# Rescheduling the score levels, layer-norm halves and weight-split prefetch across PE, ACT and DVE

A Trainium2 kernel in raw Bass, reviewed for correctness before it was run.

## The reference

~~~python
import jax, jax.numpy as jnp
from jax import lax
import numpy as np
D_MODEL = 1024
BATCH = 1
SEQ = 256
DEPTH = 2
DEC_BATCH = 8
DEC_SEQ = 8
PAST_LEN = 2048
PAGE_SIZE = 128
MIX_WIDTH = D_MODEL
A_WIDTH = MIX_WIDTH // 2
B_WIDTH = MIX_WIDTH - A_WIDTH
CHUNK_A = 128
A_HEADS = 4
A_HEAD_DIM = A_WIDTH // A_HEADS
B_EXPAND = 128
B_HEADS = B_WIDTH // B_EXPAND
B_DK = B_EXPAND
B_DV = B_WIDTH // B_HEADS
B_QK = B_HEADS * B_DK
CHUNK_B = 64
IN_COLS = 2 * A_WIDTH + 2 * B_QK + 2 * B_WIDTH
SPLITS = [A_WIDTH, 2 * A_WIDTH, 2 * A_WIDTH + B_QK, 2 * A_WIDTH + 2 * B_QK, 2 * A_WIDTH + 2 * B_QK + B_WIDTH]
D_FF = 2816
N_EXPERTS = 8
TOP_K = 2
N_DENSE = (DEPTH + 1) // 2
N_MOE = DEPTH // 2
ALPHA = (2.0 * DEPTH) ** 0.25
BETA = (8.0 * DEPTH) ** -0.25
LN_EPS = 1e-5
RMS_EPS = 1e-6
kernel_name = "hymba_gmlp_hgrn2_deepnorm_adaln_moe_step"
def layer_norm(x, w, b):
    xf = x.astype(jnp.float32)
    mu = jnp.mean(xf, -1, keepdims=True)
    var = jnp.mean(jnp.square(xf - mu), -1, keepdims=True)
    return ((xf - mu) * lax.rsqrt(var + LN_EPS) * w.astype(jnp.float32) + b.astype(jnp.float32)).astype(x.dtype)
def chunk_spatial_gate(u, vn, w_s, b_s):
    bsz, t_len = u.shape[:2]
    n_chunks = -(-t_len // CHUNK_A)
    pad = n_chunks * CHUNK_A - t_len
    vp = jnp.pad(vn, ((0, 0), (0, pad), (0, 0), (0, 0))).reshape(bsz, n_chunks, CHUNK_A, A_HEADS, A_HEAD_DIM)
    causal = jnp.tril(jnp.ones((CHUNK_A, CHUNK_A), bool))
    w = jnp.where(causal[None], w_s, 0)
    mixed = jnp.einsum('hts,bcshd->bcthd', w, vp) + b_s.T[None, None, :, :, None]
    mixed = mixed.reshape(bsz, n_chunks * CHUNK_A, A_HEADS, A_HEAD_DIM)[:, :t_len]
    return u * mixed
def hgrn2_chunked(q, k, logf, v, s0):
    bsz, t_len = q.shape[:2]
    c_len = CHUNK_B if t_len >= CHUNK_B else t_len
    n_chunks = -(-t_len // c_len)
    pad = n_chunks * c_len - t_len
    def prep(a):
        a = jnp.pad(a, ((0, 0), (0, pad), (0, 0), (0, 0)))
        return a.reshape(bsz, n_chunks, c_len, a.shape[2], a.shape[3]).transpose(1, 0, 3, 2, 4)
    qc, kc, gc, vc = prep(q), prep(k), prep(logf), prep(v)
    causal = jnp.tril(jnp.ones((c_len, c_len), bool))[:, :, None]
    def step(s, xs):
        qb, kb, gb, vb = xs
        bcum = jnp.cumsum(gb, axis=2)
        diff = bcum[:, :, :, None, :] - bcum[:, :, None, :, :]
        decay = jnp.exp(jnp.where(causal, diff, -jnp.inf))
        scores = jnp.einsum('bhtd,bhsd,bhtsd->bhts', qb, kb, decay)
        o = jnp.einsum('bhts,bhsv->bhtv', scores, vb) + jnp.einsum('bhtd,bhdv->bhtv', qb * jnp.exp(bcum), s)
        blast = bcum[:, :, -1:, :]
        s_new = jnp.exp(blast[:, :, 0, :])[..., None] * s + jnp.einsum('bhsd,bhsv->bhdv', kb * jnp.exp(blast - bcum), vb)
        return s_new, o
    s_fin, o = lax.scan(step, s0, (qc, kc, gc, vc))
    o = o.transpose(1, 0, 3, 2, 4).reshape(bsz, n_chunks * c_len, q.shape[2], v.shape[3])[:, :t_len]
    return o, s_fin
def token_mixer(h, s0, w_in, w_out, a_ln_w, a_ln_b, a_ws, a_bs, lb, b_norm_w):
    bsz, t_len, _ = h.shape
    proj = jnp.einsum('btd,de->bte', h, w_in)
    u, v, q, f, i, g = jnp.split(proj, SPLITS, axis=-1)
    u = jax.nn.gelu(u, approximate=False)
    vn = layer_norm(jax.nn.gelu(v, approximate=False), a_ln_w, a_ln_b)
    a_out = chunk_spatial_gate(u.reshape(bsz, t_len, A_HEADS, A_HEAD_DIM),
                               vn.reshape(bsz, t_len, A_HEADS, A_HEAD_DIM), a_ws, a_bs).reshape(bsz, t_len, A_WIDTH)
    lbh = lb.reshape(B_HEADS, B_DK)
    fg = lbh + (1.0 - lbh) * jax.nn.sigmoid(f.astype(jnp.float32).reshape(bsz, t_len, B_HEADS, B_DK))
    qq = jax.nn.silu(q.astype(jnp.float32)).reshape(bsz, t_len, B_HEADS, B_DK)
    ii = i.astype(jnp.float32).reshape(bsz, t_len, B_HEADS, B_DV)
    o, s_new = hgrn2_chunked(qq, 1.0 - fg, jnp.log(fg), ii, s0.astype(jnp.float32))
    o = o * lax.rsqrt(jnp.mean(o * o, -1, keepdims=True) + RMS_EPS) * b_norm_w.astype(jnp.float32)
    b_out = o.reshape(bsz, t_len, B_WIDTH) * jax.nn.silu(g.astype(jnp.float32))
    mix = jnp.concatenate([a_out, b_out.astype(h.dtype)], axis=-1)
    y = jnp.einsum('bte,ed->btd', mix, w_out)
    start = CHUNK_A * ((t_len - 1) // CHUNK_A)
    return y, s_new.astype(s0.dtype), vn[:, start:]
def swiglu(h, wg, wu, wd):
    return jnp.einsum('btf,fd->btd', jax.nn.silu(jnp.einsum('btd,df->btf', h, wg)) * jnp.einsum('btd,df->btf', h, wu), wd)
def moe_swiglu(h, w_router, e_gate, e_up, e_down):
    probs = jax.nn.softmax(jnp.einsum('btd,de->bte', h, w_router).astype(jnp.float32), axis=-1)
    top_v, top_i = lax.top_k(probs, TOP_K)
    top_v = top_v / jnp.sum(top_v, -1, keepdims=True)
    combine = jnp.sum(jax.nn.one_hot(top_i, N_EXPERTS, dtype=jnp.float32) * top_v[..., None], axis=-2)
    y = jnp.zeros_like(h)
    for e in range(N_EXPERTS):
        y = y + combine[..., e:e + 1].astype(h.dtype) * swiglu(h, e_gate[e], e_up[e], e_down[e])
    return y
def trunk(x, c, s_all, w_ada, b_ada, w_in, w_out, a_ln_w, a_ln_b, a_ws, a_bs, lb_all, b_norm_w,
          ln1_w, ln1_b, ln2_w, ln2_b, w_ff_gate, w_ff_up, w_ff_down, w_router, e_gate, e_up, e_down):
    c_act = jax.nn.silu(c)
    states, vrows = [], []
    for l in range(DEPTH):
        mod = jnp.einsum('bd,de->be', c_act, w_ada[l]) + b_ada[l]
        sh1, sc1, gt1, sh2, sc2, gt2 = [m[:, None, :] for m in jnp.split(mod, 6, axis=-1)]
        h = x * (1.0 + sc1) + sh1
        y, s_new, vn = token_mixer(h, s_all[l], w_in[l], w_out[l], a_ln_w[l], a_ln_b[l], a_ws[l], a_bs[l],
                                   lb_all[l], b_norm_w[l])
        x = layer_norm(ALPHA * x + gt1 * y, ln1_w[l], ln1_b[l])
        h = x * (1.0 + sc2) + sh2
        if l % 2 == 0:
            f_out = swiglu(h, w_ff_gate[l // 2], w_ff_up[l // 2], w_ff_down[l // 2])
        else:
            f_out = moe_swiglu(h, w_router[l // 2], e_gate[l // 2], e_up[l // 2], e_down[l // 2])
        x = layer_norm(ALPHA * x + gt2 * f_out, ln2_w[l], ln2_b[l])
        states.append(s_new)
        vrows.append(vn)
    return x, jnp.stack(states, axis=0), jnp.stack(vrows, axis=0)
def setup_inputs(seed: int = 0) -> dict:
    key = jax.random.key(seed)
    ks = jax.random.split(key, 32)
    def nrm(k, shape, scale):
        return jax.random.normal(k, shape, jnp.float32) * scale
    d = D_MODEL
    gate_offset = jnp.concatenate([jnp.zeros((2 * d,), jnp.float32), jnp.ones((d,), jnp.float32),
                                   jnp.zeros((2 * d,), jnp.float32), jnp.ones((d,), jnp.float32)])
    return {
        'x_prompt': nrm(ks[0], (BATCH, SEQ, d), 1.0),
        'x_sample': nrm(ks[1], (DEC_BATCH, DEC_SEQ, d), 1.0),
        'state_hgrn': nrm(ks[2], (DEPTH, DEC_BATCH, B_HEADS, B_DK, B_DV), 0.5),
        'c_prompt': nrm(ks[3], (BATCH, d), 1.0),
        'c_sample': nrm(ks[4], (DEC_BATCH, d), 1.0),
        'w_ada': nrm(ks[5], (DEPTH, d, 6 * d), 0.2 * d ** -0.5),
        'b_ada': nrm(ks[6], (DEPTH, 6 * d), 0.02) + gate_offset,
        'w_in': nrm(ks[7], (DEPTH, d, IN_COLS), d ** -0.5),
        'w_out': nrm(ks[8], (DEPTH, MIX_WIDTH, d), BETA * MIX_WIDTH ** -0.5),
        'a_ln_w': 1.0 + nrm(ks[9], (DEPTH, A_WIDTH), 0.02),
        'a_ln_b': nrm(ks[10], (DEPTH, A_WIDTH), 0.02),
        'a_ws': nrm(ks[11], (DEPTH, A_HEADS, CHUNK_A, CHUNK_A), CHUNK_A ** -0.5),
        'a_bs': 1.0 + nrm(ks[12], (DEPTH, A_HEADS, CHUNK_A), 0.02),
        'lb_logits': nrm(ks[13], (DEPTH, B_QK), 0.5),
        'b_norm_w': 1.0 + nrm(ks[14], (DEPTH, B_DV), 0.02),
        'ln1_w': 1.0 + nrm(ks[15], (DEPTH, d), 0.02),
        'ln1_b': nrm(ks[16], (DEPTH, d), 0.02),
        'ln2_w': 1.0 + nrm(ks[17], (DEPTH, d), 0.02),
        'ln2_b': nrm(ks[18], (DEPTH, d), 0.02),
        'w_ff_gate': nrm(ks[19], (N_DENSE, d, D_FF), d ** -0.5),
        'w_ff_up': nrm(ks[20], (N_DENSE, d, D_FF), d ** -0.5),
        'w_ff_down': nrm(ks[21], (N_DENSE, D_FF, d), BETA * D_FF ** -0.5),
        'w_router': nrm(ks[22], (N_MOE, d, N_EXPERTS), d ** -0.5),
        'e_gate': nrm(ks[23], (N_MOE, N_EXPERTS, d, D_FF), d ** -0.5),
        'e_up': nrm(ks[24], (N_MOE, N_EXPERTS, d, D_FF), d ** -0.5),
        'e_down': nrm(ks[25], (N_MOE, N_EXPERTS, D_FF, d), BETA * D_FF ** -0.5),
    }
def reference(x_prompt, x_sample, state_hgrn, c_prompt, c_sample, w_ada, b_ada, w_in, w_out, a_ln_w, a_ln_b,
              a_ws, a_bs, lb_logits, b_norm_w, ln1_w, ln1_b, ln2_w, ln2_b, w_ff_gate, w_ff_up, w_ff_down,
              w_router, e_gate, e_up, e_down):
    p = jax.nn.softmax(lb_logits.astype(jnp.float32), axis=0)
    lb_all = jnp.cumsum(p, axis=0) - p[0:1]
    weights = (w_ada, b_ada, w_in, w_out, a_ln_w, a_ln_b, a_ws, a_bs, lb_all, b_norm_w,
               ln1_w, ln1_b, ln2_w, ln2_b, w_ff_gate, w_ff_up, w_ff_down, w_router, e_gate, e_up, e_down)
    s_prompt0 = jnp.zeros((DEPTH, x_prompt.shape[0], B_HEADS, B_DK, B_DV), state_hgrn.dtype)
    y_prompt, state_hgrn_prompt, chunkv_prompt = trunk(x_prompt, c_prompt, s_prompt0, *weights)
    y_sample, state_hgrn_sample, chunkv_sample = trunk(x_sample, c_sample, state_hgrn, *weights)
    return (y_prompt, y_sample, state_hgrn_prompt, state_hgrn_sample, chunkv_prompt, chunkv_sample)
_drawn_inputs = setup_inputs
def setup_inputs(seed=0):
    import zlib
    import numpy as np
    out = dict(_drawn_inputs(seed))
    spreads = {}
    factors = {'a_ln_w': 8.018, 'a_ln_b': 8.204, 'a_bs': 4.836, 'b_norm_w': 6.038}
    for name, (base, spread) in spreads.items():
        noise = np.random.default_rng([zlib.crc32(name.encode()), seed]).standard_normal(out[name].shape)
        drawn = base * np.exp(spread * noise) if base else spread * noise
        out[name] = __import__('jax').numpy.asarray(drawn.astype(out[name].dtype))
    for name, factor in factors.items():
        out[name] = (out[name] * factor).astype(out[name].dtype)
    return out
~~~

## The kernel before

This version passed the check below.

Parts that the change does not touch are left out, as marked.

~~~python
from contextlib import ExitStack
import concourse.bass as bass
from concourse import mybir
ALU = mybir.AluOpType
ACT = mybir.ActivationFunctionType
AX = mybir.AxisListType
F32 = mybir.dt.float32
F32R = mybir.dt.float32r
I32 = mybir.dt.int32
P = 128
class Signal:
    def __init__(self, sem, per=1, base=0):
        self.sem, self.per, self.base = sem, per, base
    def at(self, turn, i=0):
        return turn * self.per + (self.base + i + 1)
def hybrid_trunk(nc, x_prompt, x_sample, state_hgrn, c_prompt, c_sample, w_ada, b_ada, w_in, w_out,
                 a_ln_w, a_ln_b, a_ws, a_bs, lb_logits, b_norm_w, ln1_w, ln1_b, ln2_w, ln2_b,
                 w_ff_gate, w_ff_up, w_ff_down, w_router, e_gate, e_up, e_down,
                 y_prompt, y_sample, st_prompt, st_sample, chunkv_prompt, chunkv_sample):
    D = x_prompt.shape[2]
    TP = x_prompt.shape[1]
    NB, DS = x_sample.shape[0], x_sample.shape[1]
    TS = NB * DS
    T = TP + TS
    DEPTH = w_ada.shape[0]
    KD = D // P
    H = a_ws.shape[1]
    AW = H * P
    NE = w_router.shape[2]
    DFF = w_ff_gate.shape[2]
    ALPHA = (2.0 * DEPTH) ** 0.25
    LN_EPS, RMS_EPS = 1e-5, 1e-6
    NM = 6 * KD
    NC = 1 + NB
    TILES = [(0, P), (P, P), (TP, TS)]
    NT = len(TILES)
    CW = 256
    SLOT = KD * CW
    NFC = DFF // CW
    LEVELS = [64, 32, 16, 8, 4, 2, 1]
    NL = len(LEVELS) + 1
    assert TP == 2 * P and D == NFC * 0 + KD * P and DEPTH == 2 and DFF % CW == 0 and DS == 8
    WIN_ORDER = [6, 7, 4, 5, 8, 9, 2, 3, 0, 1, 10, 11]
    ADA_A = 2 * KD * P // CW
    NADA = 6 * D // CW
    NWIN = len(WIN_ORDER)
    NWO = D // CW
    RAW, SPL = 4, 3
    FFN_ORDER = [("gate", 0), ("up", 0)]
# ... lines 50 to 52 left out
    MOE_ORDER = [("gate", 0), ("up", 0)]
# ... lines 54 to 56 left out
    NMC = len(MOE_ORDER)
# ... lines 58 to 72 left out
    NSPLIT = len(split_index)
    SKIP = -NMC % (RAW * SPL)
    assert (NMC + SKIP) % RAW == 0 and NMC % SPL == 0
    MOE_RAW0 = len(stream)
    with ExitStack() as ctx:
        def sb(name, shape, dt=F32, c=ctx):
            return c.enter_context(nc.sbuf_tensor(name, shape, dt))
        def signal(name, per=1, base=0):
            return Signal(ctx.enter_context(nc.semaphore(name)), per, base)
# ... lines 82 to 99 left out
        NV = NM + 4 * KD + H + 1
# ... lines 101 to 106 left out
        V_LB, V_BN = NM + 4 * KD, NM + 4 * KD + H
        with ExitStack() as c1:
# ... lines 109 to 116 left out
            S = sb("S", [P, H, T], c=c1)
# ... lines 118 to 130 left out
            D_, Z = ze[:, 0], ze[:, 1]
        with ExitStack() as c2:
# ... lines 133 to 136 left out
            G = sb("G", [P, NT, NE, P], F32R, c=c2)
            GT = sb("GT", [P, NE, T], F32R, c=c2)
# ... lines 139 to 159 left out
        bank = [ctx.enter_context(nc.psum_tensor(f"bank{i}", [P, 512], F32)) for i in range(8)]
# ... lines 161 to 184 left out
        NEV = 4 * H + 4 * NT
# ... lines 186 to 215 left out
        mx_mm = signal("mx_mm", NT)
        mx_read = signal("mx_read", NT)
        mix_hi = signal("mix_hi", 2)
        mix_lo = signal("mix_lo", 2)
        wo_mm = signal("wo_mm", KD)
        wo_read = signal("wo_read", KD)
        z_ready = signal("z_ready", 2)
        mean_mm = signal("mean_mm", 2)
        mean_ready = signal("mean_ready", 2)
        zc_ready = signal("zc_ready", 2)
        sq_ready = signal("sq_ready", 2)
        var_mm = signal("var_mm", 2)
        sd_ready = signal("sd_ready", 2)
        x_ready = signal("x_ready", 2)
        g_mm = signal("g_mm", 2)
        g_read = signal("g_read", 2)
        u_mm = signal("u_mm", 2)
        a_ready = signal("a_ready", 2)
        a_hi = signal("a_hi")
        a_lo = signal("a_lo")
# ... lines 236 to 295 left out
        RAW_USES = [sum(1 for n in range(MOE_RAW0) if n % RAW == s) for s in range(RAW)]
        @block.sync
        def _(sp):
# ... lines 299 to 308 left out
            for n, key in enumerate(stream):
                if n >= RAW:
# ... lines 311 to 313 left out
                    else:
                        sp.wait_ge(lo_ready.sem, split_index[old] + 1)
                sp.dma_start(slot_as(raw, n % RAW, key[0]), chunk_source(*key)).then_inc(raw_in[n % RAW].sem, 16)
            sp.wait_ge(rounds_ready.sem, 1)
# ... lines 318 to 429 left out
        TOP_K = 2
        GX_BANKS, SC_BANKS = (0, 4), (7, 2, 0, 4)
        NROWS, NFIRST = 7 * DEPTH + 5, 2 * NT + 1
        VTILES = [(0, 0, P), (1, P, P), (2, TP, TS)]
        @block.tensor
        def _(pe):
# ... lines 436 to 478 left out
            def win(l, w):
# ... lines 480 to 483 left out
                for m in range(NT if tok else 2):
# ... lines 485 to 497 left out
                    n_proj[0] += 1
            def level(l, i):
                if i < NL - 1:
                    pe.wait_ge(Z_ready.sem, Z_ready.at(l, i))
                if i:
                    pe.wait_ge(P_read.sem, P_read.at(l, i - 1))
                a, b = (Z, Z) if i < NL - 1 else (k, q)
                small = i == NL - 1 or LEVELS[i] < DS
                for t, t0, n in VTILES[:3 if small else 2]:
                    for h in range(H):
                        last = pe.matmul(bank[3 + t][0:n, h * P:h * P + n], a[:, h, t0:t0 + n], b[:, h, t0:t0 + n],
                                         start=True, stop=True)
                last.then_inc(lvl_done.sem, 1)
            def layer_norm(l, i):
                pe.wait_ge(z_ready.sem, z_ready.at(l, i))
                for kk in range(KD):
                    last = pe.matmul(bank[7][:, 0:T], ones[:], xT[:, kk, :], start=(kk == 0), stop=(kk == KD - 1))
                last.then_inc(mean_mm.sem, 1)
                pe.wait_ge(sq_ready.sem, sq_ready.at(l, i))
                for kk in range(KD):
                    last = pe.matmul(bank[6][:, 0:T], ones[:], hf[:, kk, :], start=(kk == 0), stop=(kk == KD - 1))
                last.then_inc(var_mm.sem, 1)
            pe.wait_ge(rows_in.sem, 16 * NROWS)
            pe.wait_ge(consts.sem, 1)
            pe.wait_ge(crow_silu.sem, 1)
            n = 0
            for t, t0, nt in VTILES:
                for half in range(2):
                    if n >= 2:
                        pe.wait_ge(first_read.sem, n - 1)
                    for kk in range(4):
                        f0 = (4 * half + kk) * P
                        last = pe.transpose(bank[1 + n % 2][:, kk * nt:(kk + 1) * nt], xtok[0:nt, t, f0:f0 + P],
                                            ident[0:nt, 0:nt])
                    last.then_inc(first_T.sem, 1)
                    n += 1
            for kk in range(KD):
                last = pe.transpose(bank[3][:, kk * NC:(kk + 1) * NC], crow[:, kk * P:(kk + 1) * P], ident[0:NC, 0:NC])
            last.then_inc(first_T.sem, 1)
            for l in range(DEPTH):
                last = pe.transpose(bank[4][:, l * NV:(l + 1) * NV], vrow[:, l, :], ident[0:NV, 0:NV])
            last.then_inc(first_T.sem, 1)
            for l in range(DEPTH):
# ... lines 541 to 544 left out
                for w in range(NWIN):
                    win(l, w)
                    if w == 1:
                        pe.wait_ge(prep_in.sem, 16 * 4 * (l + 1))
                        for h in range(H):
                            last = pe.transpose(bank[7][:, h * P:(h + 1) * P], ws[:, h, :], ident[:])
                        last.then_inc(ws_T.sem, 1)
                    if l == 0:
                        ada(0, ADA_A + w)
                    if w == 3:
                        pe.wait_ge(ws_masked.sem, l + 1)
                        for h in range(H):
                            last = pe.matmul(bank[7][0:TS, h * TS:(h + 1) * TS], rep8[:],
                                             wsT[0:DS, h, 0:DS].unsqueeze(1).to_broadcast([DS, NB, DS]),
                                             start=True, stop=True)
                        last.then_inc(ws_T.sem, 1)
                    if w >= NWIN - NL:
                        level(l, w - (NWIN - NL))
                if l == 0:
                    for c in range(ADA_A + NWIN, NADA):
                        if c == ADA_A + NWIN + 1:
                            pe.wait_ge(ws_read.sem, ws_read.at(0, 1))
                        ada(0, c)
                    ada_turn()
                pe.wait_ge(vn_ready.sem, vn_ready.at(l))
                pe.wait_ge(ws_read.sem, ws_read.at(l, 1))
                for t, t0, n in VTILES:
                    if t == 2:
                        pe.wait_ge(mx_read.sem, mx_read.at(l, 0))
# ... lines 574 to 805 left out
        def _(act):
# ... lines 807 to 811 left out
            done = [0]
            def make_hi(upto):
                while done[0] <= min(upto, NSPLIT - 1):
                    i = done[0]
                    loaded(act, stream.index(split_keys[i]))
                    if i >= SPL:
                        act.wait_ge(*chunk_end(split_keys[i - SPL]))
                    act.activation(w_hi[:, i % SPL, :], raw[:, place[split_keys[i]], :], ACT.Copy).then_inc(hi_ready.sem, 1)
                    done[0] += 1
            def ada_rows(l, c):
                i = ada_index[("ada", l, c)]
                act.wait_ge(ada_used.sem, i + 1)
                if i:
                    act.wait_ge(ada_T.sem, i)
                act.activation(nmean[0:NC, 0:CW], bank[ada_bank(l, c)][0:NC, 0:CW], ACT.Copy).then_inc(ada_row.sem, 1)
            def halves(src, ready, ready_at, sig, sig_l, dst):
                for a in range(2):
                    act.wait_ge(ready.sem, ready_at(a))
                    act.activation(dst[:, 4 * a:4 * a + 4, :], src[:, 4 * a:4 * a + 4, :], ACT.Copy).then_inc(sig.sem, 1)
            def layer_norm(l, i):
                act.wait_ge(mean_mm.sem, mean_mm.at(l, i))
                act.activation(nmean[:], bank[7][:, 0:T], ACT.Copy, scale=-1.0 / D).then_inc(mean_ready.sem, 1)
                act.wait_ge(zc_ready.sem, zc_ready.at(l, i))
                if i == 0:
                    act.wait_ge(io_out.sem, 48 * (l + 1))
                    for s_ in st_out:
                        act.wait_ge(s_.sem, 16 * s_.at(l, H // 2 - 1))
                act.activation(hf[:], xT[:], ACT.Square).then_inc(sq_ready.sem, 1)
                act.wait_ge(var_mm.sem, var_mm.at(l, i))
                act.activation(nmean[:], bank[6][:, 0:T], ACT.Sqrt, scale=1.0 / D, bias=eps[:, 0:1]).then_inc(sd_ready.sem, 1)
            act.wait_ge(rows_in.sem, 16 * NROWS)
            act.activation(crow[:], crow[:], ACT.Silu).then_inc(crow_silu.sem, 1)
            act.wait_ge(vec_ready.sem, 1)
            act.activation(lt[:, 2:4, :], lt[:, 0:2, :], ACT.Exp).then_inc(lt_exp.sem, 1)
            evs = [0]
            for c in range(ADA_A):
                ada_rows(0, c)
            for l in range(DEPTH):
                halves(hmix, h_ready, lambda a: h_ready.at(l, a), h_hi, l, act_hi)
                base = split_index[("win", l, WIN_ORDER[0])]
                for w in range(NWIN):
                    make_hi(min(base + w + 2, base + NWIN - 1))
                    what, half = WIN_ORDER[w] // 2, WIN_ORDER[w] % 2
                    for m in range(NT if what in (1, 4) else 2):
# ... lines 856 to 887 left out
                if l == 0:
                    for c in range(ADA_A + NWIN, NADA):
                        ada_rows(0, c)
                act.wait_ge(D_ready.sem, D_ready.at(l, NL - 1))
                act.activation(D_[:], D_[:], ACT.Exp).then_inc(E_ready.sem, 1)
                for t, t0, n in VTILES:
                    act.wait_ge(kd_T.sem, kd_T.at(l, t))
                    act.activation(kd[0:n, t, :], bank[3 + t][0:n, :], ACT.Copy).then_inc(kd_ready.sem, 1)
# ... lines 896 to 899 left out
                for h in range(H):
                    act.wait_ge(o_mm.sem, o_mm.at(l, h))
                    act.activation(Z[:, h, :], bank[1 + h % 2][:, 0:T], ACT.Copy)
                    act.activation(D_[:, h, :], bank[1 + h % 2][:, 0:T], ACT.Square).then_inc(o_ready.sem, 1)
                    if l == 0:
                        for c in range(6 * h, 6 * h + 6):
                            ada_rows(1, c)
                    act.wait_ge(ms_mm.sem, ms_mm.at(l, h))
                    link(act.activation(D_[:, h, :], bank[7][:, 0:T], ACT.Ln, scale=1.0 / P, bias=eps[:, 1:2]))
                    act.activation(D_[:, h, :], D_[:, h, :], ACT.Exp, scale=-0.5).then_inc(rs_ready.sem, 1)
                act.wait_ge(b_ready.sem, b_ready.at(l))
                act.activation(act_hi[:, H:2 * H, :], ug[:, H:2 * H, :], ACT.Copy).then_inc(mix_hi.sem, 1)
                base = split_index[("wout", l, 0)]
                make_hi(base + NWO - 1)
                layer_norm(l, 0)
                halves(hf, h_ready, lambda a: h_ready.at(l, 2 + a), h_hi, l, act_hi)
                if l == 0:
                    at = {key: split_index[(key[0], 0, key[1])] for key in FFN_ORDER}
                    for c in range(NFC):
                        make_hi(at[("gate", c)] + 2)
                        for m in range(2):
                            act.wait_ge(g_mm.sem, g_mm.at(c, m))
                            if c:
                                act.wait_ge(a_ready.sem, a_ready.at(c - 1, m))
                            act.activation(sil[:, m * T:(m + 1) * T], bank[1 + m][:, 0:T], ACT.Silu).then_inc(g_read.sem, 1)
                        make_hi(at[("up", c)] + 2)
                        act.wait_ge(a_ready.sem, a_ready.at(c, 1))
                        if c:
                            act.wait_ge(d_mm.sem, d_mm.at(c - 1, KD - 1))
                        act.activation(dT_hi.rearrange("p j t -> p (j t)"), aa[:, :], ACT.Copy).then_inc(a_hi.sem, 1)
                    make_hi(at[("down", NFC - 1)] + 2)
                    layer_norm(l, 1)
            act.wait_ge(rt_sub.sem, 1)
            act.activation(lg[:, 1], lg[:, 1], ACT.Exp).then_inc(rt_exp.sem, 1)
# ... lines 934 to 940 left out
            with act.Fori(0, rounds) as rd:
# ... lines 942 to 944 left out
                def expert_hi(it, first, upto, wrap=False):
                    for j in range(first, upto + 1):
                        s, use, per = moe_raw(j)
                        act.wait_ge(raw_in[s].sem, it * (16 * per) + 16 * (RAW_USES[s] + use + 1))
                        if j >= SPL:
                            act.wait_ge(*moe_end(j - SPL, it))
                        elif wrap is not None:
                            act.wait_ge(*moe_end(NMC + j - SPL, wrap))
                        act.activation(w_hi[:, (NSPLIT + j) % SPL, :], raw[:, s, :], ACT.Copy).then_inc(hi_ready.sem, 1)
                def tokens(it):
                    for half in range(2):
# ... lines 956 to 1005 left out
        def _(dve):
# ... lines 1007 to 1011 left out
            done = [0]
            def make_lo(upto):
                while done[0] <= min(upto, NSPLIT - 1):
                    i = done[0]
                    dve.wait_ge(hi_ready.sem, i + 1)
                    dve.tensor_tensor(w_lo[:, i % SPL, :], raw[:, place[split_keys[i]], :],
                                      w_hi[:, i % SPL, :].bitcast(F32), ALU.subtract).then_inc(lo_ready.sem, 1)
                    done[0] += 1
            def per_seq(m0, n=KD):
                return modT[:, m0:m0 + n, 1:NC].unsqueeze(3).to_broadcast([P, n, NB, DS])
            def samples(ap):
                return ap.rearrange("p k (b s) -> p k b s", s=DS)
            def modulate(l, i, out):
                sh, sc = 3 * KD * i, 3 * KD * i + KD
                for a in range(2):
                    ks = slice(4 * a, 4 * a + 4)
                    link(dve.tensor_tensor(samples(out[:, ks, TP:T]), samples(xT[:, ks, TP:T]), per_seq(sc + 4 * a, 4), ALU.mult))
                    dve.tensor_tensor(samples(out[:, ks, TP:T]), samples(out[:, ks, TP:T]), per_seq(sh + 4 * a, 4), ALU.add)
                    for kk in range(4 * a, 4 * a + 4):
                        last = dve.tensor_scalar(out[:, kk, 0:TP], xT[:, kk, 0:TP], modT[:, sc + kk, 0:1],
                                                 modT[:, sh + kk, 0:1], ALU.mult, ALU.add)
                    last.then_inc(h_ready.sem, 1)
                for a in range(2):
                    ks = slice(4 * a, 4 * a + 4)
                    dve.wait_ge(h_hi.sem, h_hi.at(l, 2 * i + a))
                    dve.tensor_tensor(act_lo[:, ks, :], out[:, ks, :], act_hi[:, ks, :].bitcast(F32),
                                      ALU.subtract).then_inc(h_lo.sem, 1)
                link(dve.tensor_scalar(xT[:], xT[:], ALPHA, None, ALU.mult))
            def layer_norm(l, i):
                nm = nmean[:].unsqueeze(1).to_broadcast([P, KD, T])
                dve.wait_ge(mean_ready.sem, mean_ready.at(l, i))
                dve.tensor_tensor(xT[:], xT[:], nm, ALU.add).then_inc(zc_ready.sem, 1)
                dve.wait_ge(sd_ready.sem, sd_ready.at(l, i))
                link(dve.reciprocal(nmean[:], nmean[:]))
                link(dve.tensor_tensor(xT[:], xT[:], nm, ALU.mult))
                w0 = V_LN2W if i else V_LN1W
                for kk in range(KD):
                    last = dve.tensor_scalar(xT[:, kk, :], xT[:, kk, :], vecT[:, l, w0 + kk:w0 + kk + 1],
                                             vecT[:, l, w0 + KD + kk:w0 + KD + kk + 1], ALU.mult, ALU.add)
                last.then_inc(x_ready.sem, 1)
                dve.wait_ge(x_ready.sem, x_ready.at(l, i))
            def modulation(l, part):
                a, b = (0, 2 * KD) if part == 0 else (2 * KD, NM)
                dve.wait_ge(ada_T.sem, ada_index[("ada", l, (b * P) // CW - 1)] + 1)
                bias = vecT[:, l, V_ADA + a:V_ADA + b].unsqueeze(2).to_broadcast([P, b - a, NC])
                link(dve.tensor_tensor(modT[:, a:b, :], bank[0][:, a * NC:b * NC].rearrange("p (m c) -> p m c", c=NC), bias, ALU.add))
                sc = 4 * KD if part else KD
                ins = dve.tensor_scalar(modT[:, sc:sc + KD, :], modT[:, sc:sc + KD, :], 1.0, None, ALU.add)
                ins.then_inc(mod_read.sem, 1)
                dve.wait_ge(mod_read.sem, mod_read.at(l, part))
            def add_channels(l):
# ... lines 1063 to 1065 left out
                link(dve.tensor_tensor(samples(hf[:, :, TP:T]), samples(accT[:, :, TP:T]), per_seq(5 * KD), ALU.mult))
                dve.tensor_tensor(xT[:, :, TP:T], xT[:, :, TP:T], hf[:, :, TP:T], ALU.add).then_inc(z_ready.sem, 1)
                dve.wait_ge(z_ready.sem, z_ready.at(l, 1))
            for i, (t, half) in enumerate((t, half) for t in range(NT) for half in range(2)):
# ... lines 1070 to 1083 left out
            dve.wait_ge(lt_exp.sem, 1)
            link(dve.tensor_tensor(lt[:, 5, :], lt[:, 2, :], lt[:, 3, :], ALU.add))
            link(dve.reciprocal(lt[:, 5, :], lt[:, 5, :]))
            link(dve.tensor_tensor(lt[:, 2:4, :], lt[:, 2:4, :], lt[:, 5:6, :].to_broadcast([P, 2, H]), ALU.mult))
            link(dve.tensor_tensor(lt[:, 3, :], lt[:, 2, :], lt[:, 3, :], ALU.add))
            link(dve.tensor_tensor(lbv[:, 1, 0, :], lt[:, 3, :], lt[:, 2, :], ALU.subtract))
            link(dve.tensor_tensor(lbv[:, 0, 0, :], lt[:, 2, :], lt[:, 2, :], ALU.subtract))
            link(dve.tensor_scalar(lbv[:, :, 1, :], lbv[:, :, 0, :], -1.0, 1.0, ALU.mult, ALU.add))
            for l in range(DEPTH):
                if l == 0:
                    modulation(0, 0)
                modulate(l, 0, hmix)
                base = split_index[("win", l, WIN_ORDER[0])]
                for w in range(NWIN):
                    make_lo(min(base + w + 2, base + NWIN - 1))
                    if w == 2:
                        dve.wait_ge(proj_read.sem, proj_read.at(l, 3))
                        for h in range(H):
                            last = dve.tensor_scalar(fe[:, h, :], fe[:, h, :], lbv[:, l, 1, h:h + 1], lbv[:, l, 0, h:h + 1],
                                                     ALU.mult, ALU.add)
                        link(last)
                        dve.tensor_scalar(k[:], fe[:], -1.0, 1.0, ALU.mult, ALU.add).then_inc(fg_ready.sem, 1)
                    if w == 3:
                        dve.wait_ge(lf_ready.sem, lf_ready.at(l))
                        dve.wait_ge(consts.sem, 2 + l)
                        for h in range(H):
                            last = dve.tensor_tensor_scan(bc[:, h, :], keep[:], fe[:, h, :], 0.0, ALU.mult, ALU.add)
                        last.then_inc(bc_ready.sem, 1)
                        dve.wait_ge(bc_ready.sem, bc_ready.at(l))
                    if w == 4:
                        dve.wait_ge(ws_T.sem, ws_T.at(l, 1))
                        dve.tensor_tensor(wsS[:], bank[7][0:TS, 0:H * TS].rearrange("p (h t) -> p h t", h=H),
                                          same_seq[:].unsqueeze(1).to_broadcast([TS, H, TS]), ALU.mult).then_inc(ws_read.sem, 1)
                    def blocks(ap, n, hb):
                        return ap[:, :, 0:n].rearrange("p h (b j) -> p h b j", j=2 * hb)
                    if w >= 4 and w - 4 < NL - 1:
                        i = w - 4
                        hb = LEVELS[i]
                        n = T if hb < DS else TP
                        if i:
                            dve.wait_ge(Z_ready.sem, Z_ready.at(l, i - 1))
                        b4, d4 = blocks(bc, n, hb), blocks(D_, n, hb)
                        mid = b4[:, :, :, hb - 1:hb].to_broadcast([P, H, n // (2 * hb), hb])
                        dve.tensor_tensor(d4[:, :, :, 0:hb], mid, b4[:, :, :, 0:hb], ALU.subtract)
                        dve.tensor_tensor(d4[:, :, :, hb:2 * hb], b4[:, :, :, hb:2 * hb], mid, ALU.subtract).then_inc(D_ready.sem, 1)
                        dve.wait_ge(E_ready.sem, E_ready.at(l, i))
                        if i:
                            dve.wait_ge(lvl_done.sem, lvl_done.at(l, i - 1))
                        dve.wait_ge(proj_read.sem, proj_read.at(l, 7))
                        e4, z4 = blocks(D_, n, hb), blocks(Z, n, hb)
                        dve.tensor_tensor(z4[:, :, :, 0:hb], e4[:, :, :, 0:hb], blocks(k, n, hb)[:, :, :, 0:hb], ALU.mult)
                        dve.tensor_tensor(z4[:, :, :, hb:2 * hb], e4[:, :, :, hb:2 * hb], blocks(q, n, hb)[:, :, :, hb:2 * hb],
                                          ALU.mult).then_inc(Z_ready.sem, 1)
                    def take(i):
                        dve.wait_ge(lvl_done.sem, lvl_done.at(l, i))
                        if i:
                            dve.wait_ge(P_read.sem, P_read.at(l, i - 1))
                        small = i == NL - 1 or LEVELS[i] < DS
                        for t, t0, n in VTILES[:3 if small else 2]:
                            mask = (ident[0:n, 0:n] if i == NL - 1 else lvl_mask[0:n, i, 0:n]).bitcast(I32)
                            last = dve.copy_predicated(S[0:n, :, t0:t0 + n], mask.unsqueeze(1).to_broadcast([n, H, n]),
                                                       bank[3 + t][0:n, :].rearrange("p (h t) -> p h t", h=H)[:, :, 0:n])
                        last.then_inc(P_read.sem, 1)
                    if w >= 5:
                        take(w - 5)
                    if w == 8:
                        dve.wait_ge(proj_read.sem, proj_read.at(l, 8 + 2 * NT + 2 * NT - 1))
                        link(dve.memset(vmv[:], 1.0))
                        for t, t0, n in VTILES:
                            last = dve.bn_stats(vstat[0:n, t, :], vtok[0:n, t, :])
                        link(last)
                        for t, t0, n in VTILES:
                            last = dve.bn_aggr(vmv[0:n, t, 0:2], vstat[0:n, t, :])
                        last.then_inc(v_var.sem, 1)
                        dve.wait_ge(v_sd.sem, v_sd.at(l))
                        link(dve.reciprocal(vmv[:, :, 3], vmv[:, :, 2]))
                    if w in (9, 10, 11):
                        t, t0, n = VTILES[w - 9]
                        link(dve.tensor_scalar(vtok[0:n, t, :], vtok[0:n, t, :], vmv[0:n, t, 0:1], vmv[0:n, t, 3:4],
                                               ALU.subtract, ALU.mult))
                        link(dve.tensor_tensor(vtok[0:n, t, :], vtok[0:n, t, :], lnw[0:n, :], ALU.mult))
                        last = dve.tensor_tensor(vtok[0:n, t, :], vtok[0:n, t, :], lnb[0:n, :], ALU.add)
                        if w == 11:
                            last.then_inc(vn_ready.sem, 1)
                take(NL - 1)
                dve.wait_ge(P_read.sem, P_read.at(l, NL - 1))
                for h in range(H):
                    for s0, s1, j in ((0, TP, P), (TP, T, DS)):
                        B4 = bc[:, h, s0:s1].rearrange("p (b j) -> p b j", j=j)
                        last = dve.tensor_tensor(D_[:, h, s0:s1].rearrange("p (b j) -> p b j", j=j),
                                                 B4[:, :, j - 1:j].to_broadcast([P, (s1 - s0) // j, j]), B4, ALU.subtract)
                last.then_inc(D_ready.sem, 1)
                dve.wait_ge(eb_ready.sem, eb_ready.at(l))
                dve.tensor_tensor(q[:], q[:], fe[:], ALU.mult)
                dve.wait_ge(E_ready.sem, E_ready.at(l, NL - 1))
                dve.tensor_tensor(k[:], k[:], D_[:], ALU.mult).then_inc(qk_ready.sem, 1)
                for t, t0, n in VTILES:
                    dve.wait_ge(mx_mm.sem, mx_mm.at(l, t))
                    dve.tensor_tensor(ug[:, 0:H, t0:t0 + n], ug[:, 0:H, t0:t0 + n],
# ... lines 1183 to 1185 left out
                for h in range(H):
# ... lines 1187 to 1189 left out
                    dve.tensor_tensor(iexp, itok[0:TS, 2, hs].unsqueeze(1).to_broadcast([TS, NB, P]),
                                      in_seq[:].unsqueeze(2).to_broadcast([TS, NB, P]), ALU.mult).then_inc(ix_ready.sem, 1)
                    if h == 0:
                        dve.wait_ge(mix_hi.sem, mix_hi.at(l, 0))
                        dve.tensor_tensor(act_lo[:, 0:H, :], ug[:, 0:H, :], act_hi[:, 0:H, :].bitcast(F32),
                                          ALU.subtract).then_inc(mix_lo.sem, 1)
                    dve.wait_ge(su_mm.sem, su_mm.at(l, h))
                    dk = fe[:, h, TP:T].rearrange("p (b j) -> p b j", j=DS)[:, :, DS - 1:DS].to_broadcast([P, NB, P])
                    dve.wait_ge(o_mm.sem, o_mm.at(l, h))
                    link(dve.tensor_tensor(st[:, h % 2], st[:, h % 2], dk, ALU.mult))
                    for half in range(2):
                        bs = slice(4 * half, 4 * half + 4)
                        last = dve.tensor_tensor(st[:, h % 2, bs, :], st[:, h % 2, bs, :],
                                                 bank[3 + half][:, :].rearrange("p (b v) -> p b v", v=P), ALU.add)
                    last.then_inc(st_new.sem, 1)
                    if l == 0 and h == 1:
                        modulation(1, 0)
                    dve.wait_ge(rs_ready.sem, rs_ready.at(l, h))
                    link(dve.tensor_tensor(Z[:, h, :], Z[:, h, :], D_[:, h, :], ALU.mult))
                    last = dve.scalar_tensor_tensor(ug[:, H + h, :], Z[:, h, :], vecT[:, l, V_BN:V_BN + 1], ug[:, H + h, :],
                                                    ALU.mult, ALU.mult)
                    if h == H - 1:
                        last.then_inc(b_ready.sem, 1)
                dve.wait_ge(mix_hi.sem, mix_hi.at(l, 1))
                dve.tensor_tensor(act_lo[:, H:2 * H, :], ug[:, H:2 * H, :], act_hi[:, H:2 * H, :].bitcast(F32),
                                  ALU.subtract).then_inc(mix_lo.sem, 1)
                dve.wait_ge(sp_mm.sem, sp_mm.at(l, 1))
                for h in range(H):
                    last = dve.scalar_tensor_tensor(stp[:, h, :], stp[:, h, :], fe[:, h, TP - 1:TP], bank[6][:, h * P:(h + 1) * P],
                                                    ALU.mult, ALU.add)
                last.then_inc(sp_ready.sem, 1)
                base = split_index[("wout", l, 0)]
                gt = 2 * KD
                for m in range(KD):
                    make_lo(min(base + m // 2 + 2, base + NWO - 1))
                    dve.wait_ge(wo_mm.sem, wo_mm.at(l, m))
                    b = bank[1 + m % 2]
                    dve.scalar_tensor_tensor(xT[:, m, 0:TP], b[:, 0:TP], modT[:, gt + m, 0:1], xT[:, m, 0:TP], ALU.mult, ALU.add)
                    tmp = nmean[:, 0:TS]
                    dve.tensor_tensor(tmp.rearrange("p (b s) -> p b s", s=DS), b[:, TP:T].rearrange("p (b s) -> p b s", s=DS),
                                      modT[:, gt + m, 1:NC].unsqueeze(2).to_broadcast([P, NB, DS]), ALU.mult).then_inc(wo_read.sem, 1)
                    dve.wait_ge(wo_read.sem, wo_read.at(l, m))
                    last = dve.tensor_tensor(xT[:, m, TP:T], xT[:, m, TP:T], tmp, ALU.add)
                    if m < KD - 1:
                        link(last)
                last.then_inc(z_ready.sem, 1)
                layer_norm(l, 0)
                modulate(l, 1, hf)
                if l == 0:
                    at = {key: split_index[(key[0], 0, key[1])] for key in FFN_ORDER}
                    def gather_down(c):
                        make_lo(at[("down", c)] + 2)
                        for m in range(KD):
                            i = KD * c + m
                            dve.wait_ge(d_mm.sem, i + 1)
                            b = bank[5 + i % 3][:, 0:T]
                            if c == 0:
                                dve.tensor_copy(accT[:, m, :], b).then_inc(d_read.sem, 1)
                            else:
                                dve.wait_ge(d_read.sem, i - KD + 1)
                                dve.tensor_tensor(accT[:, m, :], accT[:, m, :], b, ALU.add).then_inc(d_read.sem, 1)
                    for c in range(NFC):
                        if c:
                            gather_down(c - 1)
                        make_lo(at[("up", c)] + 2)
                        for m in range(2):
                            dve.wait_ge(u_mm.sem, u_mm.at(c, m))
# ... lines 1257 to 1287 left out
            for t in range(NT):
# ... lines 1289 to 1294 left out
                link(dve.tensor_reduce(lg[:, 2, t, :], cmp[:, 0, t], AX.X, ALU.add))
            dve.tensor_scalar(sel, lg[:, 2], TOP_K - 0.5, None, ALU.is_lt).then_inc(sel_ready.sem, 1)
            dve.wait_ge(sel_ready.sem, 1)
            link(dve.tensor_tensor(lg[:, 4], lg[:, 1], sel, ALU.mult))
# ... lines 1299 to 1318 left out
            with dve.Fori(0, rounds) as rd:
# ... lines 1320 to 1329 left out
                def expert_lo(it, first, upto):
                    for j in range(first, upto + 1):
                        s = moe_raw(j)[0]
                        dve.wait_ge(hi_ready.sem, it * NMC + (NSPLIT + j + 1))
                        dve.tensor_tensor(w_lo[:, (NSPLIT + j) % SPL, :], raw[:, s, :],
                                          w_hi[:, (NSPLIT + j) % SPL, :].bitcast(F32), ALU.subtract).then_inc(lo_ready.sem, 1)
                def tokens(it):
                    for half in range(2):
# ... lines 1338 to 1367 left out
                def add_up(it, e, following):
                    col = slice(e, e + 1) if isinstance(e, int) else bass.ds(e, 1)
                    for half in range(2):
                        dve.tensor_scalar(yf[:, 512 * half:512 * half + 512], bank[5 + half][:, :], wslot[:, col],
                                          None, ALU.mult).then_inc(y_read.sem, 1)
                    for half in range(2):
                        cols = slice(512 * half, 512 * half + 512)
# ... lines 1375 to 1378 left out
                    for m in range(KD):
                        dve.wait_ge(sc_mm.sem, sc_mm.at(it, m))
                        dve.tensor_tensor(accT[:, m, :], accT[:, m, :], bank[SC_BANKS[m % 4]][:, 0:T], ALU.add).then_inc(sc_read.sem, 1)
                first = dve.snap(rd * NE)
                expert_lo(first, 0, SPL - 1)
# ... lines 1384 to 1396 left out
_INS = ['x_prompt', 'x_sample', 'state_hgrn', 'c_prompt', 'c_sample', 'w_ada', 'b_ada', 'w_in', 'w_out', 'a_ln_w', 'a_ln_b',
        'a_ws', 'a_bs', 'lb_logits', 'b_norm_w', 'ln1_w', 'ln1_b', 'ln2_w', 'ln2_b', 'w_ff_gate', 'w_ff_up', 'w_ff_down',
        'w_router', 'e_gate', 'e_up', 'e_down']
_OUTS = [((1, 256, 1024), 'float32'), ((8, 8, 1024), 'float32'), ((2, 1, 4, 128, 128), 'float32'),
         ((2, 8, 4, 128, 128), 'float32'), ((2, 1, 128, 512), 'float32'), ((2, 8, 8, 512), 'float32')]
def kernel(**inputs):
# ... lines 1403 to 1408 left out
    for name in _INS:
        a = _np.ascontiguousarray(inputs[name])
        arrays[f"in_{name}_dram"] = a
        args.append(nc.dram_tensor(f"in_{name}_dram", a.shape, _mybir.dt.from_np(a.dtype), kind="ExternalInput").ap())
    for i, (shape, dtype) in enumerate(_OUTS):
        dt = _mybir.dt.from_np(_np.dtype(dtype))
        args.append(nc.dram_tensor(f"out_{i}_dram", shape, dt, kind="ExternalOutput").ap())
# ... lines 1416 to 1419 left out
~~~

## The change

The change removes stalls between engines without altering the arithmetic. The score levels on the tensor engine, and their predicated copies on the vector engine, move one projection turn later. The centring and squaring steps of the layer norm are split into two halves of four channel blocks, so subtraction, Square and the variance matmuls can overlap. The hi/lo splits of the output-projection chunks and the first FFN chunks are started earlier, in gaps where ACT and DVE would otherwise wait.

~~~diff
--- before.py
+++ after.py
@@ -221,10 +221,10 @@
         wo_read = signal("wo_read", KD)
         z_ready = signal("z_ready", 2)
         mean_mm = signal("mean_mm", 2)
         mean_ready = signal("mean_ready", 2)
-        zc_ready = signal("zc_ready", 2)
-        sq_ready = signal("sq_ready", 2)
+        zc_ready = signal("zc_ready", 4)
+        sq_ready = signal("sq_ready", 4)
         var_mm = signal("var_mm", 2)
         sd_ready = signal("sd_ready", 2)
         x_ready = signal("x_ready", 2)
         g_mm = signal("g_mm", 2)
@@ -512,10 +512,11 @@
                 pe.wait_ge(z_ready.sem, z_ready.at(l, i))
                 for kk in range(KD):
                     last = pe.matmul(bank[7][:, 0:T], ones[:], xT[:, kk, :], start=(kk == 0), stop=(kk == KD - 1))
                 last.then_inc(mean_mm.sem, 1)
-                pe.wait_ge(sq_ready.sem, sq_ready.at(l, i))
                 for kk in range(KD):
+                    if kk % 4 == 0:
+                        pe.wait_ge(sq_ready.sem, sq_ready.at(l, 2 * i + kk // 4))
                     last = pe.matmul(bank[6][:, 0:T], ones[:], hf[:, kk, :], start=(kk == 0), stop=(kk == KD - 1))
                 last.then_inc(var_mm.sem, 1)
             pe.wait_ge(rows_in.sem, 16 * NROWS)
             pe.wait_ge(consts.sem, 1)
@@ -557,10 +558,11 @@
                             last = pe.matmul(bank[7][0:TS, h * TS:(h + 1) * TS], rep8[:],
                                              wsT[0:DS, h, 0:DS].unsqueeze(1).to_broadcast([DS, NB, DS]),
                                              start=True, stop=True)
                         last.then_inc(ws_T.sem, 1)
-                    if w >= NWIN - NL:
-                        level(l, w - (NWIN - NL))
+                    if w > NWIN - NL:
+                        level(l, w - (NWIN - NL) - 1)
+                level(l, NL - 1)
                 if l == 0:
                     for c in range(ADA_A + NWIN, NADA):
                         if c == ADA_A + NWIN + 1:
                             pe.wait_ge(ws_read.sem, ws_read.at(0, 1))
@@ -830,14 +832,15 @@
                     act.activation(dst[:, 4 * a:4 * a + 4, :], src[:, 4 * a:4 * a + 4, :], ACT.Copy).then_inc(sig.sem, 1)
             def layer_norm(l, i):
                 act.wait_ge(mean_mm.sem, mean_mm.at(l, i))
                 act.activation(nmean[:], bank[7][:, 0:T], ACT.Copy, scale=-1.0 / D).then_inc(mean_ready.sem, 1)
-                act.wait_ge(zc_ready.sem, zc_ready.at(l, i))
                 if i == 0:
                     act.wait_ge(io_out.sem, 48 * (l + 1))
                     for s_ in st_out:
                         act.wait_ge(s_.sem, 16 * s_.at(l, H // 2 - 1))
-                act.activation(hf[:], xT[:], ACT.Square).then_inc(sq_ready.sem, 1)
+                for a in range(2):
+                    act.wait_ge(zc_ready.sem, zc_ready.at(l, 2 * i + a))
+                    act.activation(hf[:, 4 * a:4 * a + 4, :], xT[:, 4 * a:4 * a + 4, :], ACT.Square).then_inc(sq_ready.sem, 1)
                 act.wait_ge(var_mm.sem, var_mm.at(l, i))
                 act.activation(nmean[:], bank[6][:, 0:T], ACT.Sqrt, scale=1.0 / D, bias=eps[:, 0:1]).then_inc(sd_ready.sem, 1)
             act.wait_ge(rows_in.sem, 16 * NROWS)
             act.activation(crow[:], crow[:], ACT.Silu).then_inc(crow_silu.sem, 1)
@@ -906,12 +909,14 @@
                             ada_rows(1, c)
                     act.wait_ge(ms_mm.sem, ms_mm.at(l, h))
                     link(act.activation(D_[:, h, :], bank[7][:, 0:T], ACT.Ln, scale=1.0 / P, bias=eps[:, 1:2]))
                     act.activation(D_[:, h, :], D_[:, h, :], ACT.Exp, scale=-0.5).then_inc(rs_ready.sem, 1)
+                base = split_index[("wout", l, 0)]
+                make_hi(base + 1)
                 act.wait_ge(b_ready.sem, b_ready.at(l))
                 act.activation(act_hi[:, H:2 * H, :], ug[:, H:2 * H, :], ACT.Copy).then_inc(mix_hi.sem, 1)
                 base = split_index[("wout", l, 0)]
-                make_hi(base + NWO - 1)
+                make_hi(base + NWO - 1 + (SPL if l == 0 else 0))
                 layer_norm(l, 0)
                 halves(hf, h_ready, lambda a: h_ready.at(l, 2 + a), h_hi, l, act_hi)
                 if l == 0:
                     at = {key: split_index[(key[0], 0, key[1])] for key in FFN_ORDER}
@@ -1036,12 +1041,17 @@
                     dve.wait_ge(h_hi.sem, h_hi.at(l, 2 * i + a))
                     dve.tensor_tensor(act_lo[:, ks, :], out[:, ks, :], act_hi[:, ks, :].bitcast(F32),
                                       ALU.subtract).then_inc(h_lo.sem, 1)
                 link(dve.tensor_scalar(xT[:], xT[:], ALPHA, None, ALU.mult))
-            def layer_norm(l, i):
+            def layer_norm(l, i, ahead=None):
                 nm = nmean[:].unsqueeze(1).to_broadcast([P, KD, T])
                 dve.wait_ge(mean_ready.sem, mean_ready.at(l, i))
-                dve.tensor_tensor(xT[:], xT[:], nm, ALU.add).then_inc(zc_ready.sem, 1)
+                for a in range(2):
+                    ks = slice(4 * a, 4 * a + 4)
+                    dve.tensor_tensor(xT[:, ks, :], xT[:, ks, :], nmean[:].unsqueeze(1).to_broadcast([P, 4, T]),
+                                      ALU.add).then_inc(zc_ready.sem, 1)
+                if ahead is not None:
+                    make_lo(ahead)
                 dve.wait_ge(sd_ready.sem, sd_ready.at(l, i))
                 link(dve.reciprocal(nmean[:], nmean[:]))
                 link(dve.tensor_tensor(xT[:], xT[:], nm, ALU.mult))
                 w0 = V_LN2W if i else V_LN1W
@@ -1093,8 +1103,18 @@
                 if l == 0:
                     modulation(0, 0)
                 modulate(l, 0, hmix)
                 base = split_index[("win", l, WIN_ORDER[0])]
+                def take(i):
+                    dve.wait_ge(lvl_done.sem, lvl_done.at(l, i))
+                    if i:
+                        dve.wait_ge(P_read.sem, P_read.at(l, i - 1))
+                    small = i == NL - 1 or LEVELS[i] < DS
+                    for t, t0, n in VTILES[:3 if small else 2]:
+                        mask = (ident[0:n, 0:n] if i == NL - 1 else lvl_mask[0:n, i, 0:n]).bitcast(I32)
+                        last = dve.copy_predicated(S[0:n, :, t0:t0 + n], mask.unsqueeze(1).to_broadcast([n, H, n]),
+                                                   bank[3 + t][0:n, :].rearrange("p (h t) -> p h t", h=H)[:, :, 0:n])
+                    last.then_inc(P_read.sem, 1)
                 for w in range(NWIN):
                     make_lo(min(base + w + 2, base + NWIN - 1))
                     if w == 2:
                         dve.wait_ge(proj_read.sem, proj_read.at(l, 3))
@@ -1109,8 +1129,10 @@
                         for h in range(H):
                             last = dve.tensor_tensor_scan(bc[:, h, :], keep[:], fe[:, h, :], 0.0, ALU.mult, ALU.add)
                         last.then_inc(bc_ready.sem, 1)
                         dve.wait_ge(bc_ready.sem, bc_ready.at(l))
+                    if w >= 6:
+                        take(w - 6)
                     if w == 4:
                         dve.wait_ge(ws_T.sem, ws_T.at(l, 1))
                         dve.tensor_tensor(wsS[:], bank[7][0:TS, 0:H * TS].rearrange("p (h t) -> p h t", h=H),
                                           same_seq[:].unsqueeze(1).to_broadcast([TS, H, TS]), ALU.mult).then_inc(ws_read.sem, 1)
@@ -1133,20 +1155,8 @@
                         e4, z4 = blocks(D_, n, hb), blocks(Z, n, hb)
                         dve.tensor_tensor(z4[:, :, :, 0:hb], e4[:, :, :, 0:hb], blocks(k, n, hb)[:, :, :, 0:hb], ALU.mult)
                         dve.tensor_tensor(z4[:, :, :, hb:2 * hb], e4[:, :, :, hb:2 * hb], blocks(q, n, hb)[:, :, :, hb:2 * hb],
                                           ALU.mult).then_inc(Z_ready.sem, 1)
-                    def take(i):
-                        dve.wait_ge(lvl_done.sem, lvl_done.at(l, i))
-                        if i:
-                            dve.wait_ge(P_read.sem, P_read.at(l, i - 1))
-                        small = i == NL - 1 or LEVELS[i] < DS
-                        for t, t0, n in VTILES[:3 if small else 2]:
-                            mask = (ident[0:n, 0:n] if i == NL - 1 else lvl_mask[0:n, i, 0:n]).bitcast(I32)
-                            last = dve.copy_predicated(S[0:n, :, t0:t0 + n], mask.unsqueeze(1).to_broadcast([n, H, n]),
-                                                       bank[3 + t][0:n, :].rearrange("p (h t) -> p h t", h=H)[:, :, 0:n])
-                        last.then_inc(P_read.sem, 1)
-                    if w >= 5:
-                        take(w - 5)
                     if w == 8:
                         dve.wait_ge(proj_read.sem, proj_read.at(l, 8 + 2 * NT + 2 * NT - 1))
                         link(dve.memset(vmv[:], 1.0))
                         for t, t0, n in VTILES:
@@ -1164,8 +1174,9 @@
                         link(dve.tensor_tensor(vtok[0:n, t, :], vtok[0:n, t, :], lnw[0:n, :], ALU.mult))
                         last = dve.tensor_tensor(vtok[0:n, t, :], vtok[0:n, t, :], lnb[0:n, :], ALU.add)
                         if w == 11:
                             last.then_inc(vn_ready.sem, 1)
+                take(NL - 2)
                 take(NL - 1)
                 dve.wait_ge(P_read.sem, P_read.at(l, NL - 1))
                 for h in range(H):
                     for s0, s1, j in ((0, TP, P), (TP, T, DS)):
@@ -1209,8 +1220,9 @@
                     last = dve.scalar_tensor_tensor(ug[:, H + h, :], Z[:, h, :], vecT[:, l, V_BN:V_BN + 1], ug[:, H + h, :],
                                                     ALU.mult, ALU.mult)
                     if h == H - 1:
                         last.then_inc(b_ready.sem, 1)
+                make_lo(split_index[("wout", l, 0)])
                 dve.wait_ge(mix_hi.sem, mix_hi.at(l, 1))
                 dve.tensor_tensor(act_lo[:, H:2 * H, :], ug[:, H:2 * H, :], act_hi[:, H:2 * H, :].bitcast(F32),
                                   ALU.subtract).then_inc(mix_lo.sem, 1)
                 dve.wait_ge(sp_mm.sem, sp_mm.at(l, 1))
@@ -1232,9 +1244,11 @@
                     last = dve.tensor_tensor(xT[:, m, TP:T], xT[:, m, TP:T], tmp, ALU.add)
                     if m < KD - 1:
                         link(last)
                 last.then_inc(z_ready.sem, 1)
-                layer_norm(l, 0)
+                if l == 0:
+                    make_lo(base + NWO + 1)
+                layer_norm(l, 0, base + NWO + 2 if l == 0 else None)
                 modulate(l, 1, hf)
                 if l == 0:
                     at = {key: split_index[(key[0], 0, key[1])] for key in FFN_ORDER}
                     def gather_down(c):
~~~

## The check

The check is the build for the chip, then a run in the instruction-level simulator with its race detector on. The run must end, and the outputs must be finite and agree with the reference within bounds. The ways it can end:

A. it passes
B. a data race: two accesses to the same memory (SBUF, PSUM or DRAM) that nothing orders, a PSUM bank conflict among them
C. a semaphore race: a wait that different increments can meet, or an increment or clear that is not ordered with a wait and can change what the wait sees
D. deadlock or hang: instructions wait on each other for ever, whether the build finds the cycle, the simulator stops, or the run times out
E. NaN or inf turns up in an output or on the way
F. wrong values: finite, but they differ from the reference by more than the check allows
G. a read of memory that was never written or still holds another tile's data, or an access out of bounds
H. the build refuses the kernel: no space, an operand or instruction that the hardware rules do not allow, or a check of the builder such as low-precision accumulation
I. the chip stops the program with an error

## The review, before the run

**Level shift, highest risk (deadlock).** NWIN is 12 and NL is 8.
- PE now runs `level(l, w - (NWIN - NL) - 1)` for w = 5..11, which is levels 0..6, and then `level(l, NL - 1)` after the loop. That is still 8 `lvl_done` increments per layer.
- DVE runs `take(w - 6)` for w = 6..11, which is takes 0..5, then `take(NL - 2)` and `take(NL - 1)`. That is still 8 `P_read` increments.
- In turn w, DVE builds Z for level w-4 and waits for `lvl_done` of level w-5, which PE now issues in the same turn w. That level needs `Z_ready(w-5)`, from DVE turn w-1. It also needs `P_read(w-6)`, from `take(w - 6)`, which sits before the Z block in turn w.
- Had `take` stayed after the Z block, this would be a cycle. It was moved, so it is not.
- PE's `win(w)` needs the lo split made in DVE turn w-2. `make_hi(w+2)` needs the end of chunk w-1. Neither points forward.
- In turn 8 the `v_var`/`v_sd` exchange follows `lvl_done(3)` on DVE. PE reaches level 3 after `win(8)`, which has two groups and should need only reads from ACT turn 7.
- After the loop, level 7 waits for `P_read(6)`. That needs `lvl_done(6)` from PE turn 11. ACT's `ada_rows(0, 20..23)` wait behind it, but DVE needs none of them first.

**Banks 3–5 and Z.** PE still waits for `P_read(i-1)` before overwriting the banks. DVE still waits for `lvl_done(i-1)` before overwriting Z. The final writes to `D_`, `q` and `k` follow `take(NL - 1)`, so PE has finished reading Z, k and q. S updates stay ordered by the `P_read.at(l, i - 1)` wait inside `take`.

**Layer-norm halves.**
- `zc_ready` and `sq_ready` have per=4. `at(l, 2*i + a)` gives 4l+2i+a+1: values 1..4 for layer 0 and 5..8 for layer 1. Each layer norm adds two increments from one engine.
- ACT waits for both zc halves before Sqrt rewrites `nmean`, so DVE's second read of `nmean` is safe.
- PE waits for `sq_ready` at kk = 0 and kk = 4, exactly where it begins each half of `hf`.
- `sd_ready` transitively covers both DVE writes and both ACT reads of `xT`, so the multiply is ordered.
- The `io_out` and `st_out` waits still precede the first write of `hf`. The bank 6 accumulation keeps start at kk = 0 and stop at kk = 7.

**Weight prefetch.** Each `make_hi` step keeps its own waits (`loaded`, `chunk_end(i - SPL)`); only its program position moves.
- `make_hi(base + 1)` needs win turns 9 and 10 finished and wout 0 and 1 loaded. For layer 0 their raw slots should come from the last `ada(1, c)` chunks, which PE uses before `ms_mm` of the last head.
- `make_hi(base + 6)` needs wout 1..3 finished and three raw slots freed by the lo splits of wout 0..2. DVE makes those splits before or in the wout loop without needing ACT's layer norm.
- DVE's `make_lo(base + NWO + 1)` comes after the `z_ready` increment, so PE's mean can start. `make_lo(ahead)` waits on `make_hi(base + 6)`, which ACT issues before its layer norm.
- The three FFN chunks fill the three split slots, and the first `make_hi` call of ACT's FFN loop becomes a no-op. For layer 1 the extra SPL is absent.
- `w_lo` reuse is covered because `hi_ready` follows `chunk_end`.

**Numerics and build.** The same element operations run in the same accumulation order. Slices and broadcasts match: `[P, 4, T]` against four channel blocks. The moved `take` closure uses only names already bound.

**Least trusted.** The early `make_hi(base + 1)` deserves the least trust, because the buffer views and stream order are not fully shown. A scratch view such as `iexp` laid over `w_hi` would then race. An omitted user of `zc_ready` or `sq_ready` written for per=2 would also break. Nothing visible suggests either.

Chances: A 0.87, B 0.04, C 0.01, D 0.05, E 0.005, F 0.01, G 0.005, H 0.005, I 0.005.

Forecast: A.

## The result

The version passed the check.

## Which parts matter

Each of these was run through the same check:

- the change without its part at lines 839 to 913 (from `act.activation(hf[:], xT[:], ACT.Square).then_inc(sq_ready.sem, 1)`) of the kernel before: deadlocked ("DeadlockException: Deadlock detected! / simulate(): machine quiescent with 36 timeline(s) still parked — deadlock: /   core 0 I-204: parked on SemWait { wait: SyncWait { sync_type: semaphore, id: 113, ant_name: Some("lo_ready"), wait_mode: sem_ge_imm, wait_value: Some(17), wait_reg: None }, receive_overhead_ns: 0 }")
- the change without its part at lines 1113 to 1148 (from `if w == 4:`) of the kernel before: failed with a data race ("PsumBankConflict: PSUM bank conflict (core 0): DVE READ(bank3) and the earlier PE WRITE(bank3) both use PSUM bank 3, partitions 0-31, and nothing orders them: the earlier instruction is PE instruction #984 and engine DVE is only synchronized with PE instructions through #980. Two engines may not access one 2048-byte PSUM bank within the same 32-partition quadrant at the same time, reads included and whether or not their bytes overlap (here partitions 0-127 on PE and 0-127 on DVE): the bank is one single-ported RAM per partition and the hardware does not ")

## Why

The riskiest places are the moved score levels, the wider semaphore counts and the earlier weight splits.

**Score levels.** PE now runs `level(l, w - (NWIN - NL) - 1)` for w = 5..11, which is levels 0..6, and then `level(l, NL - 1)`.
- DVE matches this with `if w >= 6: take(w - 6)` (takes 0..5), then `take(NL - 2)` and `take(NL - 1)`. That gives eight `lvl_done` and eight `P_read` increments per layer.
- In one turn w, `take(w - 6)` stands before the Z block. The Z block waits for `lvl_done` of level w-5. PE issues that level after waiting for `P_read` of level w-6, which the `take` just above has already signalled. Each wait therefore looks back in DVE code order.
- If `take(w - 6)` stood after the Z block, DVE would wait for a level that itself waits for that later `take`. This is read from the code, not run.

The run without the part from `if w == 4:` on is a different slip. It brings back `take(w - 5)` for w = 5..11, which is takes 0..6, while the added `take(NL - 2)` repeats level 6.
- The first copy of take 6 has already raised `P_read` to the value that releases PE's level 7.
- The repeat waits only for values already reached, so nothing orders its reads of banks 3 to 5 against level 7's writes.
- The tool reported DVE reading bank 3 against a PE write of bank 3, with DVE synchronized only through PE instruction #980 and the write at #984. That fits this account. The log does not name the loop trip.

**Earlier splits.** On DVE, `make_lo(base + NWO + 1)` stands before `layer_norm(l, 0, ...)` for layer 0.
- It needs hi splits up to base + 5. ACT makes them with `make_hi(base + NWO - 1 + (SPL if l == 0 else 0))`, before its own `layer_norm`.
- In the old order, ACT issued those splits only after `layer_norm(l, 0)` and `halves(hf, h_ready, ...)`. The second of these waits for `h_ready`, which DVE raises in `modulate`, after the blocked `make_lo`. That is a cycle.
- The run without the ACT part deadlocked, with a waiter on `lo_ready` at 17. `make_lo` raises `lo_ready` once per split, so 17 means split 16 was missing. If the 12 `win` chunks and 4 `wout` chunks come first, split 16 is base + NWO, the first FFN chunk.
- That run also lost the two-part Square and, since the old `zc_ready` wait above line 839 stayed deleted, every `zc_ready` wait in ACT's layer norm. PE would then wait for a second `sq_ready` increment that never comes. Read from the code, either the missing splits or the missing increment is enough to stop the kernel, and the run does not separate them.

The three extra splits fit the slots. Split base + 6 reuses the slot of base + 3, and `make_hi` waits for `chunk_end(split_keys[i - SPL])` first. `make_lo(ahead)` waits for `hi_ready`, so `w_lo` inherits that order.

**Layer-norm halves.** With per = 4, `at(l, 2 * i + a)` gives 1..4 for layer 0 and 5..8 for layer 1, two increments per layer norm.
- PE waits at kk = 0 and kk = 4, which is where each half of `hf` begins.
- ACT waits for both `zc_ready` halves before the Sqrt that rewrites `nmean`, so DVE's second read of `nmean` is finished.
- Keeping per = 2 with four increments would let later waits pass early. That was not run.

**Not settled.** No run isolates `make_hi(base + 1)`, `make_lo(split_index[("wout", l, 0)])` or the halves alone. The passing run covers them as a whole.

## On a chip

The pass does not show that the reordering saves any time on a chip, and no timing is shown. The Trainium skill's page "ScalarE: Activation LUTs" says Exp and Sqrt are table fits, not fp32-exact. Nothing shown says whether the simulator reproduces those tables bit for bit.

## The review in hindsight

The forecast of A was right. The step that decided it was tracing one turn in order: Z for level w-4 needs level w-5, which needs `P_read` from "`take(w - 6)`, which sits before the Z block in turn w". The statement that ACT issues the ahead splits "before its layer norm" closed the second risk. The deadlock without the ACT part agrees with it, though that run also lost the two-part Square, which would stall PE by itself.

One sentence needs care: "Had `take` stayed after the Z block, this would be a cycle." It holds for `take(w - 6)` in that place. The old `take(w - 5)` there makes no such cycle, because take w-6 then runs in turn w-1. With that part left out, the run gave a bank conflict from a repeated take, not a deadlock. The review's count of eight takes is right for the version it read; the ninth take exists only in that partial run.

The place named as least trusted, `make_hi(base + 1)`, held in the full run. No run tests it alone.

## What to carry to other kernels

When a pipeline stage moves by one turn, list which index the producer and the consumer handle in each turn, including the turns after the loop. Check both that every wait points back in code order and that each index is consumed exactly once. A repeated consumer can find its waits already satisfied, and then read a PSUM bank that its own first copy has released. When one engine's prefetch moves ahead of a handshake, check that the matching producer on the other engine also stands ahead of it. The deadlock without the ACT part fits this, though it does not isolate it.
